# A change to a kernel

A Trainium2 kernel in Tile for eight cores. Each change is traced through the code before it is run; then its result is given, and at the end why.

## The inputs

From the reference program:

~~~python
D_MODEL = 1024
BATCH = 1
SEQ = 512
DEPTH = 2
EPS = 1e-6
D_FF = -(-8 * D_MODEL // (3 * 256)) * 256
POOL_WINDOWS = (2, 4, 8, 16)
POOL_WIDTH = D_MODEL // 2
POOL_GROUP = POOL_WIDTH // len(POOL_WINDOWS)
HGRN_HEADS = 4
HGRN_DK = 128
HGRN_DV = (D_MODEL // 2) // HGRN_HEADS
HGRN_CHUNK = 64
HGRN_KW = HGRN_HEADS * HGRN_DK
HGRN_VW = HGRN_HEADS * HGRN_DV
HYB_IN = POOL_WIDTH + 2 * HGRN_KW + 2 * HGRN_VW
HYB_OUT = POOL_WIDTH + HGRN_VW
DIL_GROUPS = ((128, 1), (512, 4), (2048, 16))
ATT_HEADS_PER_GROUP = 8
ATT_HEAD_DIM = 64
ATT_GROUP_WIDTH = ATT_HEADS_PER_GROUP * ATT_HEAD_DIM
N_ATT_HEADS = len(DIL_GROUPS) * ATT_HEADS_PER_GROUP
ATT_QKV = 3 * len(DIL_GROUPS) * ATT_GROUP_WIDTH
ATT_OUT = ATT_GROUP_WIDTH
REL_BUCKETS = 32
REL_MAX_DIST = 2048
N_HYB = (DEPTH + 1) // 2
N_ATT = DEPTH // 2
kernel_name = 'hybrid_pool_hgrn2_dilated_attn_trunk'
_drawn_inputs = setup_float32
def setup_float32(seed: int = 0) -> dict:
    key = jax.random.key(0)
    ks = jax.random.split(key, 17)
    def nrm(k, shape, scale):
        return jax.random.normal(k, shape, jnp.float32) * scale
    D = D_MODEL
    return {
        'x': nrm(ks[0], (BATCH, SEQ, D), 1.0),
        'c': nrm(ks[1], (BATCH, D), 1.0),
        'ada_w': nrm(ks[2], (DEPTH, 2, D, 3 * D), D ** -0.5),
        'ada_b': nrm(ks[3], (DEPTH, 2, 3 * D), 0.01),
        'norm_pre': 1.0 + nrm(ks[4], (DEPTH, 2, D), 0.1),
        'norm_post': 1.0 + nrm(ks[5], (DEPTH, 2, D), 0.1),
        'ffn_w_in': nrm(ks[6], (DEPTH, D, 2 * D_FF), D ** -0.5),
        'ffn_w_out': nrm(ks[7], (DEPTH, D_FF, D), D_FF ** -0.5),
        'hyb_w_in': nrm(ks[8], (N_HYB, D, HYB_IN), D ** -0.5),
        'hyb_w_out': nrm(ks[9], (N_HYB, HYB_OUT, D), HYB_OUT ** -0.5),
        'pool_w': nrm(ks[10], (N_HYB, len(POOL_WINDOWS), POOL_GROUP, POOL_GROUP), POOL_GROUP ** -0.5),
        'pool_scale': 1.0 + nrm(ks[11], (N_HYB, POOL_WIDTH), 0.1),
        'hgrn_lb_logits': nrm(ks[12], (N_HYB, HGRN_KW), 1.0),
        'hgrn_out_norm': 1.0 + nrm(ks[13], (N_HYB, HGRN_DV), 0.1),
        'att_w_qkv': nrm(ks[14], (N_ATT, D, ATT_QKV), D ** -0.5),
        'att_w_out': nrm(ks[15], (N_ATT, ATT_OUT, D), ATT_OUT ** -0.5),
        'rel_bias': nrm(ks[16], (REL_BUCKETS, N_ATT_HEADS), 0.5),
    }
def setup_float32(seed=0):
    import zlib
    import numpy as np
    out = dict(_drawn_inputs(seed))
    spreads = {}
    factors = {}
    for name, (base, spread) in spreads.items():
        noise = np.random.default_rng([zlib.crc32(name.encode()), seed]).standard_normal(out[name].shape)
        drawn = base * np.exp(spread * noise) if base else spread * noise
        out[name] = __import__('jax').numpy.asarray(drawn.astype(out[name].dtype))
    for name, factor in factors.items():
        out[name] = (out[name] * factor).astype(out[name].dtype)
    return out
def setup_inputs():
    return {k: jnp.asarray(v).astype(jnp.bfloat16) for k, v in setup_float32(0).items()}
~~~

## The kernel

This version passes the check below. Parts that the changes do not touch are left out, as marked.

~~~python
import math
import ml_dtypes
import numpy as np
import concourse.bass as bass
from concourse import mybir
BF = mybir.dt.bfloat16
F32 = mybir.dt.float32
I32 = mybir.dt.int32
U16 = mybir.dt.uint16
AF = mybir.ActivationFunctionType
ALU = mybir.AluOpType
AX = mybir.AxisListType
CORES = ("core_a", "core_b", "hbm")
GROUPS = [list(range(8))]
EPS = 1e-6
NEG = -1e30
POOL_WINDOWS = (2, 4, 8, 16)
def input_shard_spec():
    return {
        "ada_w": (None, None, None, CORES),
        "ada_b": (None, None, CORES),
        "ffn_w_out": (None, CORES, None),
        "pool_w": (None, ("core_a", "core_b"), "hbm", None),
        "pool_scale": (None, ("core_a", "core_b")),
        "hgrn_out_norm": (None, "hbm"),
        "att_w_out": (None, CORES, None),
    }
def _bf(a):
    return np.asarray(a, np.float32).astype(ml_dtypes.bfloat16)
def _tables():
    p = np.arange(128)
    same = (p[:, None] // 64 == p[None, :] // 64) & (p[:, None] % 16 == p[None, :] % 16)
    sel = same.astype(np.float32) / 1024.0
    ident = np.eye(128, dtype=np.float32)
# ... lines 35 to 54 left out
    def bucket(d):
        d = max(d, 0)
        if d < 16:
            return d
        v = np.float32(np.log(np.float32(d) / np.float32(16.0))) / np.float32(math.log(128.0)) * np.float32(16.0)
        return min(16 + int(v), 31)
# ... lines 61 to 68 left out
    onehot = np.zeros((1, 4, 128), np.float32)
# ... lines 70 to 72 left out
ROW = 0.95
class Plan:
    def __init__(self):
        self.free = dict(PE=0.0, DVE=0.0, ACT=0.0, POOL=0.0)
        self.wrote, self.read, self.by = {}, {}, {}
        self.dma = 0.0
        self.fine = set()
        self.alias = {}
        self.sent = 0.0
        self.held = set()
        self.turn = {}
    def key(self, x):
        a = x[:]
        n = a.tensor.name
        k = self.alias.get(n, n)
        return (k, a.offset) if n in self.fine else k
    def slot(self, label, name, bufs, psum):
        if not psum:
            return f"{label}.{name}.{self.turn.get((label, name), 0) % bufs}"
        keys = [f"{label}.{name}.{i}" for i in range(bufs)]
        return min(keys, key=lambda k: (k in self.held, self.read.get(k, (0.0,))[0]))
    def ready(self, tiles):
        t = 0.0
        for x in tiles:
            if isinstance(x, Slots):
                k = self.slot(x.label, x.only, x.bufs, True)
                t = max(t, self.read.get(k, (0.0,))[0] + 0.1, self.wrote.get(k, 0.0))
            else:
                t = max(t, self.wrote.get(self.key(x), 0.0) + 0.15)
        return t
# ... lines 103 to 123 left out
    def load(self, dst, us, at):
        self.dma = max(self.dma, at + 1.2) + us
        k = self.key(dst)
        self.wrote[k], self.by[k] = self.dma + 1.5, "DMA"
    def handshake(self):
        self.free["POOL"] = max(self.free["POOL"], self.sent) + 0.8
    def exchange(self, dst, src, us):
        t = max(self.free["POOL"], self.wrote.get(self.key(src), 0.0) + 0.1) + 0.45
        self.free["POOL"] = t
        self.dma = max(t, self.dma) + us
        self.sent = self.dma
        k = self.key(dst)
        self.wrote[k], self.by[k] = self.dma + 0.2, "DMA"
class Slots:
    def __init__(self, pool, plan, label, bufs, only=None):
        self.pool, self.plan, self.label, self.bufs, self.only = pool, plan, label, bufs, only
    def tile(self, shape, dt, name, **kw):
        t = self.pool.tile(shape, dt, name=name, **kw)
        self.plan.alias[t[:].tensor.name] = self.plan.slot(self.label, name, kw.get("bufs", self.bufs), self.only)
        self.plan.turn[(self.label, name)] = self.plan.turn.get((self.label, name), 0) + 1
        return t
def _cost(eng, fn, out, ins):
# ... lines 146 to 156 left out
    if eng == "DVE":
        return 0.06 + m * (0.00055 if fn in ("tensor_copy", "tensor_scalar", "memset") and m <= 512 and out.dtype == BF else 0.00115)
    if eng == "ACT":
        return 0.06 + m * 0.00084
    return 0.55 if m <= 2 else 0.08 + m * 0.0019
class Eng:
    def __init__(self, real, name, plan):
        self._real, self._name, self._plan = real, name, plan
    def __getattr__(self, fn):
# ... lines 166 to 168 left out
        def call(*args, **kw):
            res = real(*args, **kw)
            aps = [a for a in list(args) + list(kw.values()) if hasattr(a, "tensor")]
            outs, ins = aps[:1], aps[1:]
            if "accum_out" in kw:
                outs.append(kw["accum_out"])
            cost = _cost(self._name, fn, aps[0], ins) + (0.09 if "accum_out" in kw and self._name == "ACT" else 0.0)
            self._plan.op(self._name, cost, outs, ins)
            return res
        return call
def drive(plan, streams, fill):
    live = []
    n = 0
    while live or n < len(streams):
        while n < len(streams):
            live.append([(-1, [], None), n, streams[n]])
            n += 1
        front = plan.free["PE"]
        cand = []
        for e in live:
            (rank, tiles, when), i, g = e
            if callable(when) and not when():
                continue
            cand.append((max(plan.ready(tiles), when if isinstance(when, float) else 0.0, front), rank, i, e))
        urgent = min([c[0] for c in cand if c[1] <= 0.6], default=1e9) - front
        chain = min([c[0] for c in cand if c[1] <= 0.3], default=1e9) - front
        spare = [c for c in cand if not (c[1] == ROW and chain < 1.2) and not (c[1] >= 1.2 and urgent < 0.3)]
        cand = spare or cand
        soon = min(c[0] for c in cand) + 0.3
        t, _, _, e = min((c for c in cand if c[0] <= soon), key=lambda c: (c[1], c[0], c[2]))
        if t > front + 0.2:
            fill(t - front)
# ... lines 201 to 205 left out
def kernel(tc, ins, outs):
    nc = tc.nc
    M = Plan()
    V, S, P, T = (Eng(e, n, M) for e, n in ((nc.vector, "DVE"), (nc.scalar, "ACT"), (nc.gpsimd, "POOL"), (nc.tensor, "PE")))
    SP = nc.sync
    out = outs[0]
    sel_n, ident_n, anti_n, pools_n, m16_n, oh_n, relc_n, onehot_n = _tables()
    pid = nc.sync.partition_id()
    from contextlib import ExitStack
    with ExitStack() as es:
        cp = es.enter_context(tc.sbuf_pool(name="const", bufs=1))
        wk = Slots(es.enter_context(tc.sbuf_pool(name="work", bufs=2)), M, "wk", 2)
        mm = Slots(es.enter_context(tc.psum_pool(name="mm", bufs=3)), M, "mm", 3, "mmt")
        wm = es.enter_context(tc.psum_pool(name="wm", bufs=1))
        yo = Slots(es.enter_context(tc.psum_pool(name="yo", bufs=2)), M, "yo", 2, "yot")
        ch = Slots(es.enter_context(tc.psum_pool(name="ch", bufs=1)), M, "ch", 1)
        es.enter_context(tc.manual_schedule())
        def ctile(shape, dt, name):
            return cp.tile(shape, dt, name=name)
        def inl(arr, name, dt, eng):
            t = nc.inline_tensor(arr, name=name)
            s = ctile(list(arr.shape), dt, name + "_sb")
            eng.dma_start(out=s[:], in_=t[:])
            return s
        ccol = ctile([128, 8], BF, "ccol")
        SP.dma_start(out=ccol[:], in_=ins["c"].rearrange("o (p k) -> p (o k)", p=128))
        adaw = [cp.tile([128, 8, 384], BF, name="adaw", bufs=3) for s in range(3)]
        def adaw_src(s):
            return ins["ada_w"][s // 2, s % 2].rearrange("(p k) n -> p k n", p=128)
        for k in (0, 4):
            SP.dma_start(out=adaw[0][:, k : k + 4, :], in_=adaw_src(0)[:, k : k + 4, :])
        xs = []
        xv = ins["x"][0].rearrange("(h b R t) (q n) -> R h b q t n", h=2, b=2, t=16, q=4)
        for h in range(2):
            xo = ctile([128, 256], BF, f"xo{h}")
            for b in range(2):
                SP.dma_start(out=xo[b * 64 : (b + 1) * 64], in_=xv[bass.ds(pid, 1), h, b].rearrange("o q t n -> (o q) t n"))
            xs.append(xo)
        sel = inl(sel_n, "selc", F32, S)
        ident = inl(_bf(ident_n), "identc", BF, P)
        abc = ctile([128, 3], BF, "abc")
        P.dma_start(out=abc[:], in_=ins["ada_b"][0, 0].rearrange("(j p) -> p j", p=128))
        gcol = ctile([128, 8], BF, "gcol")
        P.dma_start(out=gcol[:], in_=ins["norm_pre"][0, 0].rearrange("(c p) -> p c", p=128))
        onehot = inl(_bf(onehot_n), "onehotc", BF, P)
        selq = inl(_bf(onehot_n[0]), "selqc", BF, P)
        grow = wk.tile([4, 8, 256], BF, name="mall", bufs=1)
        for i, nm in enumerate(("norm_pre", "norm_post")):
            P.dma_start(out=grow[:, i * 4 : i * 4 + 4, :], in_=ins[nm].rearrange("l s (q n) -> q (l s) n", q=4))
        adab = ctile([1, 4, 384], BF, "adab")
        P.dma_start(out=adab[:], in_=ins["ada_b"].rearrange("l s n -> (l s n)").unsqueeze(0).rearrange("o (v n) -> o v n", v=4))
        pw = ctile([64, 128], BF, "pw")
        P.dma_start(out=pw[:], in_=ins["pool_w"][0, 0])
        psc = ctile([128, 1], BF, "psc")
        P.dma_start(out=psc[:], in_=ins["pool_scale"].rearrange("o n -> n o"))
        hgn = ctile([128, 1], BF, "hgn")
        P.dma_start(out=hgn[64:128, :], in_=ins["hgrn_out_norm"].rearrange("o n -> n o"))
        hd = pid // 2
        hyq = ctile([128, 8, 256], BF, "hyq")
        hyv = ctile([128, 8, 256], BF, "hyv")
        hv = ins["hyb_w_in"][0].rearrange("(c p) n -> p c n", p=128)
        m16 = ctile([128, 640], U16, "m16")
# ... lines 268 to 277 left out
        m16t = nc.inline_tensor(m16_n, name="m16c")
        plt = nc.inline_tensor(_bf(pools_n.reshape(4, 128, 384)), name="poolc")
        antit = nc.inline_tensor(_bf(anti_n), name="antic")
        ohtt = nc.inline_tensor(_bf(oh_n), name="ohc")
        rct = nc.inline_tensor(_bf(relc_n), name="relc")
        who = ins["hyb_w_out"][0]
        loads = []
        loaded = {}
        def ld(key, dst, src, us):
            loads.append((key, dst, src, us))
        def hy(a, n, off):
            return hyv[:, :, a - 256 : a - 256 + n], hv[:, :, bass.ds(off, n)]
        SP.dma_start(out=hyq[:, :, 0:128], in_=hv[:, :, bass.ds(hd * 128 + 512, 128)])
        SP.dma_start(out=hyq[:, :, 128:256], in_=hv[:, :, bass.ds(hd * 128 + 1024, 128)])
# ... lines 292 to 297 left out
        def ld_wo():
            ld("wpo", wpo[:], who[bass.ds(hd * 128, 128), :], 0.8)
            ld("wpo", wcat[64:128, :], who[bass.ds(pid * 64 + 512, 64), :], 0.4)
        def ld_ada(s):
            if s == 3:
                adaw.append(None)
            n = 4 if s == 1 else 2
            for k in range(0, 8, n):
                ld(f"adaw{s}", lambda k=k: adaw[s][:, k : k + n, :], adaw_src(s)[:, k : k + n, :], 0.3 * n)
        def ld_ffn(l):
            v = ins["ffn_w_in"][l].rearrange("(c p) n -> p c n", p=128)
            d = 2 if l else 4
            for c in range(0, 8, d):
                for ab in range(2):
                    ld(f"win{l}", win[l][:, c : c + d, ab * 352 : ab * 352 + 352], v[:, c : c + d, bass.ds(pid * 352 + ab * 2816, 352)], 0.275 * d)
            wo = ins["ffn_w_out"][l]
            for c in range(2):
                ld(f"wout{l}", wout[l][:, c, :], wo[c * 128 : (c + 1) * 128, :], 0.8)
            ld(f"wout{l}", wout[l][0:96, 2, :], wo[256:352, :], 0.6)
# ... lines 317 to 329 left out
        ld_ffn(1)
        flags = set()
        def loader():
            left = {}
# ... lines 334 to 336 left out
            for i, (key, dst, src, us) in enumerate(loads):
                if key == "bias" and "late" not in flags:
                    flags.add("late")
                    yield 3, [], M.dma - 1.5
                if callable(dst):
                    if key == "adaw3" and adaw[3] is None:
                        while "rows0" not in flags:
                            yield 3, [], lambda: "rows0" in flags
                        adaw[3] = cp.tile([128, 8, 384], BF, name="adaw", bufs=3)
                    dst = dst()
                if i == 0 or "late" in flags:
                    corner = dst
                    while len(corner.shape) > 2:
                        corner = corner[:, 0]
                    nc.vector.memset(corner[0:1, 0:1], 0.0)
# ... lines 352 to 354 left out
                if left[key] == 0:
                    loaded[key] = True
                yield (0.2, [], M.dma - 1.5) if "late" in flags else (-1, [], None)
        mhalf = ctile([128, 2], F32, "mhalf")
        V.memset(mhalf[:], -0.5)
        def rpow(dst, src, n):
            P.tensor_tensor(dst, src, mhalf[:, 0:n], op=ALU.pow)
        warm_ps = wm.tile([128, 256], F32, name="warm")
        warm_in = ctile([128, 256], BF, "warm_in")
        V.memset(warm_in[:], 0.0)
        def warm(n):
            for _ in range(n):
                T.matmul(warm_ps[:], warm_in[:, 0:128], warm_in[:])
        cth = ctile([128, 8], F32, "cth")
        S.activation(cth[:], ccol[:], AF.Tanh, scale=0.5)
        csl = ctile([128, 8], BF, "csl")
        chf = ctile([128, 8], F32, "chf")
        V.tensor_scalar(chf[:], ccol[:], 0.5, None, op0=ALU.mult)
        V.scalar_tensor_tensor(csl[:], cth[:], 1.0, chf[:], op0=ALU.add, op1=ALU.mult)
        ones1 = ctile([1, 1], BF, "ones1")
        V.memset(ones1[:], 1.0)
        AA, GG, SHX, XE = {}, {}, {}, {}
        def exchange(stream, dst, make, **pat):
            print("XCH", stream, round(M.free["PE"],2))
            with tc.collective(replica_groups=GROUPS, shared_outs=[dst], sems=1, stream=stream) as cc:
                M.handshake()
                src = make()
                inc = cc.remote_dma_broadcast_einops(dst, src, remote_sem=cc.sems[0], **pat)
                cc.wait_inc(cc.sems[0], inc, acquire=[dst])
                M.exchange(dst, src, 0.05 if stream == "m" else 1.46)
        callc = ctile([128, 8, 3], BF, "callc")
        def col_mods():
            pc = mm.tile([128, 512], F32, name="mmt")
            for k in range(8):
                for j in range(3):
                    T.matmul(pc[:, j : j + 1], adaw[0][:, k, j * 128 : (j + 1) * 128], csl[:, k : k + 1], start=(k == 0 and j == 0), stop=(k == 7), skip_group_check=True)
            mc = ctile([128, 3], BF, "mc")
            V.tensor_tensor(mc[:], pc[:, 0:3], abc[:], op=ALU.add)
            return mc[:]
        def x_stats(h):
            sq = wk.tile([128, 256], F32, name="sqs")
            ss = wk.tile([128, 3], F32, name="ss")
            S.activation(sq[:], xs[h][:], AF.Square, accum_out=ss[:, 0:1])
            return ss
        pts = {}
        def first_norm(h, ss):
            st = mm.tile([128, 512], F32, name="mmt")
            T.matmul(st[:, 0:1], sel[:], ss[:, 0:1])
            xe = wk.tile([128, 1], F32, name=f"xe{h}")
            V.tensor_scalar(xe[:], st[:, 0:1], EPS, None, op0=ALU.add)
            r2 = wk.tile([128, 1], F32, name="r2")
            rpow(r2[:], xe[:], 1)
            XE[h] = xe
            hh = wk.tile([128, 256], BF, name="hh")
            V.tensor_scalar(hh[:], xs[h][:], r2[:], None, op0=ALU.mult)
            pt = ch.tile([128, 2, 128], BF, name=f"ch{h}")
            for j in range(2):
                T.transpose(pt[:, j, :], hh[:, j * 128 : (j + 1) * 128], ident[:])
            pts[h] = pt
        def gathered(h, s, make):
            ag = wk.tile([128, 8, 256], BF, name=f"ag{h}", bufs=1)
            exchange(f"s{h}", ag[:], make, repeat="R p f -> S p R f")
            v = ag[:].rearrange("p R (j b q t) -> p j q b R t", j=2, b=2, q=4)
            return v
        def first_apply(h, aac, shc):
            def make():
                hs = wk.tile([128, 256], BF, name="hs")
                hv_ = hs[:].rearrange("p (j b q t) -> p j q b t", j=2, b=2, q=4)
                pv = pts[h][:].rearrange("p j (b q t) -> p j q b t", b=2, q=4)
                for c in range(8):
                    q, j = divmod(c, 2)
                    V.tensor_scalar(hv_[:, j, q], pv[:, j, q], aac[:, c : c + 1], shc[:, c : c + 1], op0=ALU.mult, op1=ALU.add)
                return hs[:]
            return gathered(h, 0, make)
        def chunks_of(v):
            return [v[:, c % 2, c // 2] for c in range(8)]
        def contiguous(v):
            res = []
            for b in range(2):
                hc = wk.tile([128, 4, 2, 8, 16], BF, name=f"hc{b}", bufs=2)
                for j in range(2):
                    if b:
                        S.copy(hc[:, :, j], v[:, j, :, b])
                    else:
                        V.tensor_copy(hc[:, :, j], v[:, j, :, b])
                res.append(hc)
            return res
        def stationary(hc, c, b):
            return hc[b][:].rearrange("p q j R t -> p (q j) (R t)")[:, c]
        gains = ctile([128, 8, 256], BF, "gains")
        def row_product(row, i, s):
            ps = mm.tile([128, 512], F32, name="mmt")
            for k in range(8):
                T.matmul(ps[0:1, 0:384], csl[:, k : k + 1], adaw[s][:, k, :], start=(k == 0), stop=(k == 7))
                if k == 3 and s == 1:
                    yield 1.2, [], None
            V.tensor_tensor(row[:, i * 384 : (i + 1) * 384], ps[0:1, 0:384], adab[:, s, :], op=ALU.add)
            flags.add(f"rows{s}")
            yield 1.5, [], None
        def new_row():
            return wk.tile([1, 768], BF, name="mrow", bufs=1)
        def mod_rows(subs, row):
            for i, s in enumerate(subs):
                if s > 0:
                    yield from wait_load(f"adaw{s}", 1.5)
                    yield ROW if s > 1 else 1.2, [mm], (lambda: ("tail", 0) in hst) if s > 1 else None
                    yield from row_product(row, i, s)
            if subs[0]:
                yield 1.5, [row], lambda: ("ag", 0, 1) in hst
            allr = wk.tile([1, 8, 768], BF, name="mall", bufs=1)
            exchange("m", allr[:], lambda: row[:], repeat="R p f -> S p R f")
            yield 1.2, [allr, mm], lambda: "gains" in flags
            for i, s in enumerate(subs):
                def vec(off, ln, i=i):
                    res = []
                    while ln > 0:
                        R, o = divmod(off, 384)
                        m = min(ln, 384 - o)
                        res.append((allr[0:1, R, i * 384 + o : i * 384 + o + m], m))
                        off += m
                        ln -= m
                    return res
                def spread(base):
                    pa = mm.tile([128, 256], F32, name="mmt")
                    for q in range(4):
                        o = 0
                        for ap, m in vec(base + q * 256, 256):
                            T.matmul(pa[:, o : o + m], onehot[0:1, q, :], ap, start=(q == 0 and o == 0), stop=(q == 3), skip_group_check=True)
                            o += m
                    return pa
                pa = spread(2048)
                gg = ctile([128, 256], BF, f"GG{s}")
                V.tensor_tensor(gg[:], pa[:], gains[:, 4 + s, :], op=ALU.mult)
                GG[s] = gg
                yield 1.2, [mm], None
                if s == 0:
                    continue
                pa = spread(1024)
                aa = ctile([128, 256], F32, f"AA{s}")
                V.scalar_tensor_tensor(aa[:], pa[:], 1.0, gains[:, s, :], op0=ALU.add, op1=ALU.mult)
                yield 1.2, [mm], None
                psh = mm.tile([128, 512], F32, name="mmt")
                for c in range(8):
                    (ap, m), = vec(c * 128, 128)
                    T.matmul(psh[:, c : c + 1], ap, ones1[:])
                shx = ctile([128, 2, 2, 4, 16], BF, f"SHX{s}")
                pv = psh[:, 0:8].rearrange("p (q j) -> p j q", j=2)
                for b in range(2):
                    V.tensor_copy(shx[:, :, b, :, :], pv.unsqueeze(3).broadcast_to([128, 2, 4, 16]))
                AA[s], SHX[s] = aa, shx
                yield 1.2, [mm], None
        def prep_gains():
            yield 1.5, [], 8.0
            for i in (2, 0, 1, 3):
                ps = mm.tile([128, 512], F32, name="mmt")
                T.matmul(ps[:], selq[:], grow[:, 2 * i : 2 * i + 2, :].rearrange("q s n -> q (s n)"))
                S.copy(gains[:, 2 * i : 2 * i + 2, :].rearrange("p s n -> p (s n)"), ps[:])
                yield 1.5, [mm], None
            flags.add("gains")
            yield 1.5, [], None
        def prep_wcat():
            pwt = mm.tile([128, 64], BF, name="mmt")
            T.transpose(pwt[:], pw[:], ident[0:64, 0:64])
            pwts = ctile([128, 64], BF, "pwts")
            V.tensor_copy(pwts[:], pwt[:])
            pscf = ctile([128, 1], F32, "pscf")
# ... lines 521 to 523 left out
            V.tensor_scalar(hgf[64:128, :], hgn[64:128, :], 0.5, None, op0=ALU.mult)
            S.activation(wcat[64:128, :], wcat[64:128, :], AF.Copy, scale=hgf[64:128, :])
            yield 0.9, [wpo, wcat, yo], None
            for n in range(2):
                ps = yo.tile([128, 512], F32, name="yot")
                T.matmul(ps[0:64, :], pwts[:], wpo[:, n * 512 : (n + 1) * 512])
                S.copy(wcat[0:64, n * 512 : (n + 1) * 512], ps[0:64, :])
                yield 0.9, [yo], None
            flags.add("wcat")
            yield 4, [], None
        load_tiles = {"wpo": [wpo, wcat], "bias": [anti, oht, relm]}
        def wait_load(key, rank=4):
            yield rank, load_tiles[key] if key in load_tiles else [adaw[int(key[-1])]], lambda: key in loaded
            flags.add(key)
        def background():
            yield from mod_rows([0, 1], row01)
            yield from mod_rows([2, 3], new_row())
        def bias():
            yield from wait_load("bias")
            yield from prep_bias()
        def fold_out():
            yield from wait_load("wpo", 0.9)
            yield from prep_wcat()
        def chain(h, s, rs):
            yield 0, [rs], lambda: s in GG and (s == 3 or s + 1 in SHX)
            xcur = xs[h]
            py = ch.tile([128, 264], F32, name=f"ch{h}")
            for r in range(8):
                T.matmul(py[:, 0:256], ident[:], rs[:, r, :], start=(r == 0), stop=(r == 7))
            last = s == 3
            sq = wk.tile([128, 256], F32, name="sqs")
            ss = wk.tile([128, 3], F32, name="ss")
            yg = wk.tile([128, 256], F32, name="yg")
            S.activation(sq[:], py[:, 0:256], AF.Square, accum_out=ss[:, 0:1])
            V.tensor_tensor(yg[:], py[:, 0:256], GG[s][:], op=ALU.mult)
            n = 1
            if not last:
                n = 3
                sq2 = wk.tile([128, 256], F32, name="sqs")
                S.activation(sq2[:], yg[:], AF.Square, accum_out=ss[:, 1:2])
                sq3 = wk.tile([128, 256], F32, name="sqd", bufs=1)
# ... lines 565 to 567 left out
            v1 = wk.tile([128, 1], F32, name="v1")
            V.tensor_scalar(v1[:], py[:, 256:257], EPS, None, op0=ALU.add)
            r1 = wk.tile([128, 1], F32, name="r1")
            rpow(r1[:], v1[:], 1)
            yield 0, [r1], None
            xn = wk.tile([128, 256], BF if last else F32, name=f"x{h}{'f' if last else ''}")
            if last:
                V.scalar_tensor_tensor(xn[:], yg[:], r1[:], xcur[:], op0=ALU.mult, op1=ALU.add)
                return xn
            t1 = wk.tile([128, 1], F32, name="t1")
            V.tensor_scalar(t1[:], py[:, 257:258], r1[:], py[:, 258:259], op0=ALU.mult, op1=ALU.add)
            xe = wk.tile([128, 1], F32, name=f"xe{h}")
            V.scalar_tensor_tensor(xe[:], t1[:], r1[:], XE[h][:], op0=ALU.mult, op1=ALU.add)
            XE[h] = xe
            xg = wk.tile([128, 1], F32, name="xg")
            V.tensor_scalar(xg[:], xe[:], EPS, None, op0=ALU.max)
            r2 = wk.tile([128, 1], F32, name="r2")
            rpow(r2[:], xg[:], 1)
            V.scalar_tensor_tensor(xn[:], yg[:], r1[:], xcur[:], op0=ALU.mult, op1=ALU.add)
            xs[h] = xn
            yield 0, [r2], None
            hh = wk.tile([128, 256], BF, name="hh")
            V.scalar_tensor_tensor(hh[:], xn[:], r2[:], AA[s + 1][:], op0=ALU.mult, op1=ALU.mult)
            yield 0, [hh], None
            pt = ch.tile([128, 2, 128], BF, name=f"ch{h}")
            def make():
                for j in range(2):
                    T.transpose(pt[:, j, :], hh[:, j * 128 : (j + 1) * 128], ident[:])
                hs = wk.tile([128, 256], BF, name="hs")
                V.tensor_tensor(hs[:], pt[:].rearrange("p j n -> p (j n)"), SHX[s + 1][:].rearrange("p j b q t -> p (j b q t)"), op=ALU.add)
                return hs[:]
            v = gathered(h, s + 1, make)
            hst[("ag", h, s + 1)] = True
            yield 1, [v], None
            return v
        def scatter(h, units, ysb=None):
            ysb = ysb or wk.tile([128, 8, 256], BF, name=f"ysb{h}", bufs=1)
            rs = wk.tile([128, 8, 256], BF, name=f"rs{h}", bufs=1)
            def make():
                units(ysb)
                return ysb[:]
            exchange(f"s{h}", rs[:], make, rearrange="R (S t) b n -> S (b t) R n")
            return rs
        def evac(ysb, ps, b, n, scale=1.0):
            dst = ysb[:, b * 4 + n * 2 : b * 4 + n * 2 + 2, :].rearrange("p a n -> p (a n)")
            if n == 0:
                S.activation(dst, ps, AF.Copy, scale=scale)
            else:
                V.tensor_scalar(dst, ps, scale, None, op0=ALU.mult)
        def ffn(h, l, v):
            yield 1, [win[l], wout[l], mm], lambda: f"wout{l}" in loaded
            hT = chunks_of(v)
            act = wk.tile([128, 3, 256], BF, name=f"act{h}", bufs=1)
            for m in range(3):
                w = 128 if m < 2 else 96
                ps = mm.tile([128, 2, 256], F32, name="mmt")
                for ab in range(2):
                    for c in range(8):
                        o = ab * 352 + m * 128
                        T.matmul(ps[0:w, ab, :], win[l][:, c, o : o + w], hT[c], start=(c == 0), stop=(c == 7))
                        if c == 3 or (c == 7 and ab == 0):
                            yield 1, [], None
                th = wk.tile([128, 256], F32, name="fth")
                S.activation(th[0:w, :], ps[0:w, 0, :], AF.Tanh, scale=0.5)
                t2 = wk.tile([128, 256], F32, name="ft2")
                V.scalar_tensor_tensor(t2[0:w, :], th[0:w, :], 1.0, ps[0:w, 0, :], op0=ALU.add, op1=ALU.mult)
                V.tensor_tensor(act[0:w, m, :], t2[0:w, :], ps[0:w, 1, :], op=ALU.mult)
                yield (0.8 if m == 2 else 1), ([act, yo] if m == 2 else [mm]), None
            ysb = wk.tile([128, 8, 256], BF, name=f"ysb{h}", bufs=1)
            def piece(ps, b, n, ks):
                for k in ks:
                    kw = 128 if k < 2 else 96
                    T.matmul(ps[:], act[0:kw, k, b * 128 : (b + 1) * 128], wout[l][0:kw, k, n * 512 : (n + 1) * 512], start=(k == 0), stop=(k == 2))
            for n in range(2):
                ps = yo.tile([128, 512], F32, name="yot")
# ... lines 643 to 645 left out
            def units(ysb):
                for n in range(2):
                    ps = mm.tile([128, 512], F32, name="mmt")
                    piece(ps, 1, n, (0, 1, 2))
                    evac(ysb, ps[:], 1, n, 0.5)
            return scatter(h, units, ysb)
        hst = {}
        levels = M.fine
        side = []
        def v_part(h, v, hc, yt, vu):
            yield 0.9, [hyv] + (hc or [v]), lambda: "hyw" in loaded and (h == 0 or len(hst[("vu", 0)]) == 2)
            if h:
                hc = contiguous(v)
                yield 0.9, hc + [yo], None
            for b in range(2):
                ps = yo.tile([128, 512], F32, name="yot")
# ... lines 662 to 670 left out
            pp = mm.tile([128, 2, 64], F32, name="mmt")
# ... lines 672 to 680 left out
        def mixer0(h, v):
            LV = 0.5 + 0.1 * h
            hT = chunks_of(v)
            hc = None if h else contiguous(v)
            qf = mm.tile([128, 2, 256], F32, name="mmt")
# ... lines 686 to 692 left out
            th = wk.tile([128, 2, 256], F32, name="hth", bufs=1)
            S.activation(th[:], qf[:], AF.Tanh, scale=0.5)
            QK = ctile([128, 2, 256], BF, f"QK{h}")
            tot = [wk.tile([128, 256 >> i], F32, name=f"htot{i}", bufs=2) for i in range(8)]
            E = P if h else V
# ... lines 698 to 703 left out
            A = wk.tile([128, 2, 128], BF, name=f"hA{h}", bufs=1)
            A01 = wk.tile([128, 128], BF, name=f"hA01{h}", bufs=1)
            vu, gates = [], []
            hst[("vu", h)] = vu
            yt = wk.tile([128, 2, 128], BF, name="hyt")
            side.append(v_part(h, v, hc, yt, vu))
            yield LV, [QK], (lambda: ("tail", 0) in hst) if h else None
            pd = mm.tile([128, 2, 128], F32, name="mmt")
# ... lines 712 to 718 left out
            lv = ch.tile([128, 2, 2, 64], F32, name=f"ch{h}")
            levels.add(lv[:].tensor.name)
            Kf, Qf = QK[:, 1, :], QK[:, 0, :]
            for li, L in enumerate((1, 2, 4, 8, 16, 32, 64, 128)):
# ... lines 723 to 729 left out
                    def nxt(pl=pl, li=li, L=L):
                        V.copy_predicated(
                            A[:].rearrange("p b (n two l) -> p (b n) two l", two=2, l=L)[:, :, 1, :],
                            m16[:, li * 128 : (li + 1) * 128].rearrange("p (n l) -> p n l", l=L),
                            pl.rearrange("p b (n l) -> p (b n) l", l=L),
                        )
                elif L == 32:
                    pl = mm.tile([128, 2, 128], F32, name="mmt")
# ... lines 738 to 743 left out
                elif L == 64:
                    pl = mm.tile([128, 2, 128], F32, name="mmt")
# ... lines 746 to 748 left out
                else:
                    px = mm.tile([128, 128], F32, name="mmt")
# ... lines 751 to 765 left out
            if h == 1:
                yield LV, [QK], lambda: ("K", 0) in hst
                px = mm.tile([128, 2, 256], F32, name="mmt")
# ... lines 769 to 771 left out
                AX2 = wk.tile([128, 2, 256], BF, name="hAX", bufs=1)
# ... lines 773 to 776 left out
            po = mm.tile([128, 2, 128], F32, name="mmt")
            ss = wk.tile([128, 2], F32, name="hss")
# ... lines 779 to 787 left out
            for b in range(2):
                sq = wk.tile([128, 128], F32, name="hsq")
                S.activation(sq[:], po[:, b, :], AF.Square, accum_out=ss[:, b : b + 1])
            hv1 = wk.tile([128, 2], F32, name="hv1")
            V.tensor_scalar(hv1[:], ss[:], 1.0 / 128.0, EPS, op0=ALU.mult, op1=ALU.add)
            r = wk.tile([128, 2], F32, name="hr")
            rpow(r[:], hv1[:], 2)
            actT = wk.tile([128, 2, 128], BF, name="hactT")
            for b in range(2):
                gth = wk.tile([128, 64], F32, name="gth")
                S.activation(gth[:], vu[b][:, 192:256], AF.Tanh, scale=0.5)
                gt = wk.tile([128, 64], F32, name=f"gate{b}")
# ... lines 800 to 804 left out
            ptp = mm.tile([128, 2, 128], BF, name="mmt")
# ... lines 806 to 809 left out
        def out1(h, lhs, w):
            def units(ysb):
                for b in range(2):
                    for n in range(2):
                        ps = (yo if b == 0 else mm).tile([128, 512], F32, name="yot" if b == 0 else "mmt")
                        T.matmul(ps[:], lhs(b), w[:, n * 512 : (n + 1) * 512])
                        evac(ysb, ps[:], b, n)
            return scatter(h, units)
# ... lines 818 to 820 left out
        TT = ctile([128, 3, 512], BF, "TTb")
        TR = ctile([128, 3, 512], BF, "TRb")
        def prep_bias():
            vd = nc.dram_tensor("vd", [2, 3, 640], BF)
            vr = ctile([3, 2, 640], BF, "vr")
            for o in range(2):
                for a, n in ((0, 512), (512, 128)):
                    ps = mm.tile([128, 512], F32, name="mmt")
                    T.matmul(ps[0:3, 0:n], relm[:], oht[:, o, a : a + n])
                    S.copy(vr[:, o, a : a + n], ps[0:3, 0:n])
                SP.dma_start(out=vd[o], in_=vr[:, o, :])
                yield 4, [], None
            yield 4, [], M.dma + 2.0
            for o, t in ((0, TT), (1, TR)):
                for g in range(3):
                    SP.dma_start(out=t[:, g, :], in_=bass.AP(tensor=vd[o].tensor, offset=o * 1920 + g * 640, ap=[[1, 128], [1, 512]]))
                yield 4, [], M.dma + 1.5
            flags.add("bt")
            yield 4, [], None
        def mixer1(h, v):
            yield 1, [v, TT, TR, wqk, wao], lambda: "bt" in flags and "wao" in loaded
            hT = chunks_of(v)
            hc = contiguous(v)
            t0 = h * 256
            for m in range(3):
                ps = mm.tile([128, 256], F32, name="mmt")
# ... lines 847 to 850 left out
                for idx in (2 * m, 2 * m + 1):
                    hf = idx % 2
                    src = ps[hf * 64 : hf * 64 + 64, :]
                    t, g = divmod(idx, 3)
                    dst = (qa if t == 0 else ka)[0:64, g, t0 : t0 + 256]
                    sc = 0.125 if t == 0 else 1.0
# ... lines 857 to 861 left out
            for b in range(2):
                ps = mm.tile([128, 512], F32, name="mmt")
                for c in range(8):
                    T.matmul(ps[:, 0:192], stationary(hc, c, b), wqk[:, c, 384:576], start=(c == 0), stop=(c == 7))
                S.copy(va[h * 2 + b][:, :, 0:64], ps[:, 0:192].rearrange("p (g e) -> p g e", g=3))
                yield 1, ([qa, ka, mm] if b else [mm]), None
            nms = []
            for bl in range(2):
                b = h * 2 + bl
                m3 = wk.tile([128, 3], F32, name="am3")
                for g in range(3):
                    kb0 = max(0, b - 1) if g == 0 else 0
                    W = 128 * (b + 1 - kb0)
                    ps = mm.tile([128, 512], F32, name="mmt")
                    T.matmul(ps[:, 0:W], anti[:], TR[:, g, 512 - W : 512], start=True, stop=False)
                    T.matmul(ps[:, 0:W], qa[0:64, g, b * 128 : (b + 1) * 128], ka[0:64, g, kb0 * 128 : (b + 1) * 128], start=False, stop=True)
                    V.reduce_max(m3[:, g : g + 1], ps[:, 0:W], axis=AX.X)
                    yield 0.8, [mm], None
                nm = wk.tile([128, 1], BF, name="anm")
                V.tensor_reduce(nm[:], m3[:], axis=AX.X, op=ALU.max, negate=True)
                nms.append(nm)
            yield 0.6, nms + [mm], None
            pr = mm.tile([1, 2, 128], F32, name="mmt")
            for bl in range(2):
                T.matmul(pr[:, bl, :], nms[bl][:], ident[:])
            V.tensor_copy(qa[64:65, :, t0 : t0 + 256], pr[:].rearrange("o b n -> o (b n)").unsqueeze(1).broadcast_to([1, 3, 256]))
            yield 0.7, [qa, mm], None
            units = []
            for kb in range(h * 2 + 2):
                for g in range(3):
                    qb = [b for b in range(h * 2, h * 2 + 2) if b >= kb and (g != 0 or b - kb <= 1)]
                    if qb:
                        units.append((kb, g, qb))
            units.sort(key=lambda u: len(u[2]))
            pend = []
            for i in range(0, len(units), 2):
                grp = units[i : i + 2]
                ps = mm.tile([128, 2, 256], F32, name="mmt")
                PT = wk.tile([128, 2, 256], BF, name="aPT", bufs=6)
                for j, (kb, g, qb) in enumerate(grp):
                    w = 128 * len(qb)
                    d0 = (qb[0] - kb) * 128
                    T.matmul(ps[:, j, 0:w], anti[:], TT[:, g, d0 : d0 + w], start=True, stop=False)
                    T.matmul(ps[:, j, 0:w], ka[:, g, kb * 128 : (kb + 1) * 128], qa[:, g, qb[0] * 128 : qb[0] * 128 + w], start=False, stop=True)
                ws = [128 * len(u[2]) for u in grp]
                if len(grp) == 2 and ws[0] == ws[1]:
                    S.activation(PT[:, :, 0 : ws[0]], ps[:, :, 0 : ws[0]], AF.Exp)
                else:
                    for j in range(len(grp)):
                        S.activation(PT[:, j, 0 : ws[j]], ps[:, j, 0 : ws[j]], AF.Exp)
                for j, (kb, g, qb) in enumerate(grp):
                    for bi, b in enumerate(qb):
                        pend.append((b - h * 2, PT[:, j, bi * 128 : (bi + 1) * 128], va[kb][:, g, :]))
                yield 0.7, ([mm] if i + 2 < len(units) else [PT, yo]), None
            oT = wk.tile([64, 2, 128], BF, name="aoT")
            po = yo.tile([128, 2, 65], F32, name="yot")
            ons = []
            for bl in range(2):
                mine = [p for p in pend if p[0] == bl]
                for i, (_, pt_, v_) in enumerate(mine):
                    T.matmul(po[:, bl, :], pt_, v_, start=(i == 0), stop=(i == len(mine) - 1))
            rl = wk.tile([128, 2], F32, name="arl")
            V.reciprocal(rl[:].unsqueeze(2), po[:, :, 64:65])
            for bl in range(2):
                on = wk.tile([128, 64], BF, name="aon")
                V.tensor_scalar(on[:], po[:, bl, 0:64], rl[:, bl : bl + 1], None, op0=ALU.mult)
                ons.append(on)
            yield 0.3, ons + [mm], None
            ptp = mm.tile([64, 2, 128], BF, name="mmt")
            for bl in range(2):
                T.transpose(ptp[:, bl, :], ons[bl][:], ident[:])
            S.copy(oT[:], ptp[:])
            return out1(h, lambda b: oT[:, b, :], wao)
        first = {}
        def half(h):
            v = first[h]
            yield 1, [v], None
            for s, fn in enumerate((mixer0, lambda h, v: ffn(h, 0, v), mixer1, lambda h, v: ffn(h, 1, v))):
                rs = yield from fn(h, v)
                v = yield from chain(h, s, rs)
            fo = wk.tile([128, 8, 256], BF, name=f"rs{h}", bufs=1)
            exchange(f"s{h}", fo[:], lambda: v[:], repeat="R (b t) n -> S (R t) b n", sizes=dict(t=16))
            SP.dma_start(
                out=out[0, h * 256 : (h + 1) * 256, :].rearrange("(b p) d -> p b d", b=2),
                in_=fo[:].rearrange("p (b q) n -> p b (q n)", b=2),
            )
        sss = [x_stats(h) for h in range(2)]
        first_norm(0, sss[0])
        exchange("m", callc[:], col_mods, repeat="R p f -> S p R f")
        first_norm(1, sss[1])
        cm = callc[:].rearrange("p R j -> p (R j)")
        aac = ctile([128, 8], F32, "aac")
        V.scalar_tensor_tensor(aac[:], cm[:, 8:16], 1.0, gcol[:], op0=ALU.add, op1=ALU.mult)
        shc = ctile([128, 8], F32, "shc")
        V.tensor_copy(shc[:], cm[:, 0:8])
        first[0] = first_apply(0, aac, shc)
        first[1] = first_apply(1, aac, shc)
        P.memset(ka[64:65, :, :], 1.0)
        for i in range(4):
            P.memset(va[i][:, :, 64:65], 1.0)
        row01 = new_row()
        for _ in row_product(row01, 0, 0):
            pass
        warm(4)
        M.dma = 4.5
        for e in M.free:
            M.free[e] = 0.0
        M.free["PE"] = 1.0
        for h in range(2):
            M.wrote[M.key(first[h])] = 2.2 + 1.8 * h
        side += [loader(), half(0), half(1), fold_out(), background(), prep_gains(), bias()]
        drive(M, side, lambda dt: warm(min(16, int((dt - 0.05) * 4.3))))
~~~

## The check

Each version is built for the chip and then run in the instruction-level simulator with its race detector on. The run must end, and the outputs must be finite and agree with the reference within bounds. A version can fail by a data race, a semaphore race, a deadlock, NaN or inf, wrong values, a read of memory that it has not written, or a refusal by the build. The simulator fills memory that was never written with NaN and refuses most reads of bytes that still belong to an earlier tile. Tile gives a tile its slot at its first write; tiles of one tag take their slots in the order in which the code first writes them, while other ready work may be reordered; a deadlock over slots is found when the kernel is built. The race detector takes semaphore waits and drains, with what follows from them, as order. Queue order serves between TensorE's matmuls and transposes, except in the row-tile case below; on another engine it does not order a compute instruction's write after an earlier compute instruction's read, whatever the distance. It also counts as data races, when nothing orders them, two engines on one PSUM bank and 32-partition quadrant, reads included; two matmuls from different row tiles of one tiling mode into one bank and quadrant; and two Pool instructions in which different Q7 cores both read or both write the same 16 partitions, the cores being counted from each operand's start partition. A wait on an engine's compute instruction covers its earlier compute instructions. Most reads of SBUF or PSUM bytes last written under another tensor's name are refused, padding included.

## Change 1, to the kernel above

~~~diff
--- before.py
+++ after.py
@@ -247,9 +247,8 @@
         P.dma_start(out=abc[:], in_=ins["ada_b"][0, 0].rearrange("(j p) -> p j", p=128))
         gcol = ctile([128, 8], BF, "gcol")
         P.dma_start(out=gcol[:], in_=ins["norm_pre"][0, 0].rearrange("(c p) -> p c", p=128))
-        onehot = inl(_bf(onehot_n), "onehotc", BF, P)
         selq = inl(_bf(onehot_n[0]), "selqc", BF, P)
-        grow = wk.tile([4, 8, 256], BF, name="mall", bufs=1)
+        grow = ctile([4, 8, 256], BF, "grow")
         for i, nm in enumerate(("norm_pre", "norm_post")):
             P.dma_start(out=grow[:, i * 4 : i * 4 + 4, :], in_=ins[nm].rearrange("l s (q n) -> q (l s) n", q=4))
         adab = ctile([1, 4, 384], BF, "adab")
@@ -442,67 +441,59 @@
         def stationary(hc, c, b):
             return hc[b][:].rearrange("p q j R t -> p (q j) (R t)")[:, c]
         gains = ctile([128, 8, 256], BF, "gains")
-        def row_product(row, i, s):
+        def col_product(mc, i, s):
             ps = mm.tile([128, 512], F32, name="mmt")
             for k in range(8):
-                T.matmul(ps[0:1, 0:384], csl[:, k : k + 1], adaw[s][:, k, :], start=(k == 0), stop=(k == 7))
-                if k == 3 and s == 1:
-                    yield 1.2, [], None
-            V.tensor_tensor(row[:, i * 384 : (i + 1) * 384], ps[0:1, 0:384], adab[:, s, :], op=ALU.add)
+                for j in range(3):
+                    T.matmul(ps[:, j : j + 1], adaw[s][:, k, j * 128 : (j + 1) * 128], csl[:, k : k + 1], start=(k == 0 and j == 0), stop=False, skip_group_check=True)
+            for j in range(3):
+                T.matmul(ps[:, j : j + 1], adab[:, s, j * 128 : (j + 1) * 128], ones1[:], start=False, stop=True, skip_group_check=True)
+            V.tensor_copy(mc[:, i * 3 : i * 3 + 3], ps[:, 0:3])
             flags.add(f"rows{s}")
-            yield 1.5, [], None
-        def new_row():
-            return wk.tile([1, 768], BF, name="mrow", bufs=1)
-        def mod_rows(subs, row):
-            for i, s in enumerate(subs):
-                if s > 0:
-                    yield from wait_load(f"adaw{s}", 1.5)
-                    yield ROW if s > 1 else 1.2, [mm], (lambda: ("tail", 0) in hst) if s > 1 else None
-                    yield from row_product(row, i, s)
-            if subs[0]:
-                yield 1.5, [row], lambda: ("ag", 0, 1) in hst
-            allr = wk.tile([1, 8, 768], BF, name="mall", bufs=1)
-            exchange("m", allr[:], lambda: row[:], repeat="R p f -> S p R f")
-            yield 1.2, [allr, mm], lambda: "gains" in flags
-            for i, s in enumerate(subs):
-                def vec(off, ln, i=i):
-                    res = []
-                    while ln > 0:
-                        R, o = divmod(off, 384)
-                        m = min(ln, 384 - o)
-                        res.append((allr[0:1, R, i * 384 + o : i * 384 + o + m], m))
-                        off += m
-                        ln -= m
-                    return res
-                def spread(base):
-                    pa = mm.tile([128, 256], F32, name="mmt")
-                    for q in range(4):
-                        o = 0
-                        for ap, m in vec(base + q * 256, 256):
-                            T.matmul(pa[:, o : o + m], onehot[0:1, q, :], ap, start=(q == 0 and o == 0), stop=(q == 3), skip_group_check=True)
-                            o += m
-                    return pa
-                pa = spread(2048)
-                gg = ctile([128, 256], BF, f"GG{s}")
-                V.tensor_tensor(gg[:], pa[:], gains[:, 4 + s, :], op=ALU.mult)
-                GG[s] = gg
-                yield 1.2, [mm], None
-                if s == 0:
-                    continue
-                pa = spread(1024)
+        def over_tokens(cols, X, copy):
+            for b in range(2):
+                copy(X[:, :, b, :, :], cols.rearrange("p (q j) -> p j q", j=2).unsqueeze(3).broadcast_to([128, 2, 4, 16]))
+        def spread(X):
+            pa = mm.tile([128, 256], F32, name="mmt")
+            for j in range(2):
+                T.matmul(pa[:, j * 128 : (j + 1) * 128], X[:, j].rearrange("p b q t -> p (b q t)"), ident[:])
+            return pa
+        def expand(s, cols, full=True):
+            X = wk.tile([128, 2, 2, 4, 16], BF, name="xg", bufs=1)
+            over_tokens(cols[:, 16:24], X, S.copy)
+            if full:
+                Y = wk.tile([128, 2, 2, 4, 16], BF, name="xa", bufs=1)
+                over_tokens(cols[:, 8:16], Y, S.copy)
+                shx = ctile([128, 2, 2, 4, 16], BF, f"SHX{s}")
+                over_tokens(cols[:, 0:8], shx, V.tensor_copy)
+            yield 1.2, [X, mm], lambda: "gains" in flags
+            pa = spread(X)
+            gg = ctile([128, 256], BF, f"GG{s}")
+            V.tensor_tensor(gg[:], pa[:], gains[:, 4 + s, :], op=ALU.mult)
+            GG[s] = gg
+            if full:
+                yield 1.2, [Y, mm], None
+                pa = spread(Y)
                 aa = ctile([128, 256], F32, f"AA{s}")
                 V.scalar_tensor_tensor(aa[:], pa[:], 1.0, gains[:, s, :], op0=ALU.add, op1=ALU.mult)
-                yield 1.2, [mm], None
-                psh = mm.tile([128, 512], F32, name="mmt")
-                for c in range(8):
-                    (ap, m), = vec(c * 128, 128)
-                    T.matmul(psh[:, c : c + 1], ap, ones1[:])
-                shx = ctile([128, 2, 2, 4, 16], BF, f"SHX{s}")
-                pv = psh[:, 0:8].rearrange("p (q j) -> p j q", j=2)
-                for b in range(2):
-                    V.tensor_copy(shx[:, :, b, :, :], pv.unsqueeze(3).broadcast_to([128, 2, 4, 16]))
                 AA[s], SHX[s] = aa, shx
-                yield 1.2, [mm], None
+            yield 1.2, [mm], None
+        def mod_cols(subs):
+            n = len(subs)
+            mc = ctile([128, 3 * n], BF, f"mc{subs[0]}")
+            for i, s in enumerate(subs):
+                yield from wait_load(f"adaw{s}", 1.5)
+                yield ROW if s > 1 else 1.2, [mm], (lambda: ("tail", 0) in hst) if s > 1 else None
+                col_product(mc, i, s)
+            if subs[0] > 1:
+                yield 1.5, [mc], lambda: ("ag", 0, 1) in hst
+            allc = ctile([128, 8, 3 * n], BF, f"allc{subs[0]}")
+            exchange("m", allc[:], lambda: mc[:], repeat="R p f -> S p R f")
+            yield 1.2, [allc], lambda: "gains" in flags
+            for i, s in enumerate(subs):
+                cols = ctile([128, 24], BF, f"cols{s}")
+                V.tensor_copy(cols[:].rearrange("p (R j) -> p R j", j=3), allc[:, :, 3 * i : 3 * i + 3])
+                yield from expand(s, cols[:])
         def prep_gains():
             yield 1.5, [], 8.0
             for i in (2, 0, 1, 3):
@@ -536,8 +527,10 @@
             yield rank, load_tiles[key] if key in load_tiles else [adaw[int(key[-1])]], lambda: key in loaded
             flags.add(key)
         def background():
-            yield from mod_rows([0, 1], row01)
-            yield from mod_rows([2, 3], new_row())
+            yield 1.2, [mm], lambda: "gains" in flags
+            yield from expand(0, cm, False)
+            yield from mod_cols([1])
+            yield from mod_cols([2, 3])
         def bias():
             yield from wait_load("bias")
             yield from prep_bias()
@@ -959,10 +952,8 @@
         P.memset(ka[64:65, :, :], 1.0)
         for i in range(4):
             P.memset(va[i][:, :, 64:65], 1.0)
-        row01 = new_row()
-        for _ in row_product(row01, 0, 0):
-            pass
-        warm(4)
+        flags.add("rows0")
+        warm(14)
         M.dma = 4.5
         for e in M.free:
             M.free[e] = 0.0
~~~

### Trace

1. Hunks in order.
 - Setup: `onehot` and its DMA go. `grow` moves from the `wk` tag "mall" to its own const tile of 4096 B.
 - Modulation: `row_product`, `new_row` and `mod_rows` go, and the tags "mrow" and "mall" with them. `col_product`, `over_tokens`, `spread`, `expand` and `mod_cols` arrive, with `wk` tags "xg" (bufs=1) and "xa" (bufs=1) and const tiles mc1, mc2, allc1, allc2, cols1 to cols3. They use PSUM tag "mmt" and stream "m".
 - `background` takes s=0 from `cm`, then `[1]`, then `[2, 3]`.
 - Before `drive`: `flags.add("rows0")` and `warm(14)` replace the first row product.

2. `col_product` values. `adaw[s][:, k, j*128:(j+1)*128]` is [128,128] stationary and `csl[:, k:k+1]` is [128,1] moving, so column j of `ps` receives chunk j of the core's 384 columns. Row index p*8+k matches the `(p k)` layout of `ccol`. The bias matmul has `adab[:, s, j*128...]` as [1,128] and `ones1` as [1,1], giving [128,1]. ones1 is memset at setup, and adab is filled by its DMA. All operands are bf16, in SBUF, from partition 0.

3. Do the written-bits hold? Only k=0, j=0 has start, which by the Trainium skill's PSUM page clears the bits of the whole bank in the written quadrants. At k=0, j=1 and j=2 find clear bits and overwrite. At k=4 all three columns add; at k=7 likewise. The three K=1 matmuls then add, with start=False. No later start falls in the group, so no partial sum is lost.

4. Is K=1 after K=128 a row-tile conflict? The K=1 matmuls all start at partition 0, so they share one row tile. The K=128 ones use the full array, a different tiling mode, so this is not a pair of different row tiles of one mode. The skill also says that matmuls complete in program order. Closed.

5. Exchange. `mc1` is [128,3] and `allc1` [128,8,3], the shapes already used for `callc`; `mc2` is [128,6] and `allc2` [128,8,6]. The pattern "R p f -> S p R f" fits both. Every column of mc is written: i=0 writes 0:3, i=1 writes 3:6. Stream "m" still carries three exchanges in the same program on every core, each with its own collective block and `cc.wait_inc(..., acquire=[dst])`. Each destination is a separate const tile, so no peer writes over an older tile there.

6. Column order. Core R, column j is chunk 3R+j of 24. `cols[:].rearrange("p (R j) -> p R j", j=3)` stores precisely that. Shift is 0:8, scale 8:16 and gate 16:24. For s=0, `cm` has the same order, with `abc` already added. `cm` is assigned before `drive` first enters `background`, so the closure resolves.

7. `over_tokens` and `spread`. Chunk c = 2q+j becomes X[p, j, b, q, t] for b=0 and b=1, so all 256 elements are written. With X[:, j] stationary and `ident` moving, output [m, n] is X[n, j, m] where m = b*64+q*16+t. That is the partition layout of `xo`, and the column j*128+n within quarter q is feature q*256+j*128+n. The old gate and scale images agree. The second j starts a new group in the bank: its start clears bits but not data, and the first group is finished. Closed by the data surviving.

8. SHX and the other operands. `shx[:, :, b, :, :]` gets both b from VectorE, and the chain reads it flattened as "p (j b q t)", like the transposed tile. ScalarE reads and writes SBUF for X and Y, and VectorE takes one PSUM input with `gains`. No two-PSUM instruction appears.

9. Generator order. Can `drive` starve? s=0 waits for "gains", which `prep_gains` sets after four trips. `expand(1)` publishes `SHX[1]`; then chain(0,0) can run and set `("ag",0,1)`, which `[2, 3]` awaits. Neither needs the other's later part. "rows0" is set before drive, so the loader may allocate adaw[3]; the old slot's printed readers are `col_mods` matmuls, already issued. Other waits in left-out loader and drive lines are not judged.

10. PSUM slots. The old `row_product(1)` held an "mmt" slot across a yield; `col_product` and `spread` hold none, since the VectorE read follows in the same segment. No new held slot can close a cycle on "mmt".

11. Name clash. `chain` already has `xg = wk.tile([128, 1], F32, name="xg")` with the default two buffers, while `expand` asks for tag "xg" with bufs=1. Sizes may differ under a tag, as the slot takes the maximum, and both tiles are fully written before being read. The printed lines do not settle how unequal bufs are reconciled.

12. Could the shared tag deadlock? The s=0 and s=1 X tiles are released before any chain reaches xg, because chain(h,0) needs `SHX[1]`, set after both spreads. For s=2, chain(1,0) might write xg between X and `spread(X)`. With two slots that single xg takes the other slot and nothing blocks. For s=3, chain(h,1) is the only candidate chain, since chain(h,2) needs `SHX[3]`; its two halves are far apart. With one slot, VectorE would wait for a spread later in PE order, and a transpose placed before it would close a cycle. That needs a narrow interleaving that the printed part of `drive` does not establish. This remains open as a risk.

13. Gains and space. `grow` is written by its two DMAs on all four partitions and eight rows under its new name before `prep_gains` reads. Removing "mall" (12288 B), "mrow" (1536 B) and `onehot` (1024 B) outweighs 4096 B plus roughly 1.5 KiB, so space shrinks. Printed uses of `onehot` are all removed. `warm(14)` adds TensorE matmuls into `warm_ps` alone.

14. Weighing: arithmetic, PSUM bits, layout and exchange all hold. The riskiest access is X under tag "xg"; given separate slots, `yield 1.2, [X, mm]` followed by `spread(X)` closes its use, and `s + 1 in SHX` keeps most chains away. A build refusal over unequal bufs, or a slot deadlock, is the remaining doubt. The forecast is a pass.

Verdict before the run: it passes the check (chance of passing: 64 in 100).

### Result

The version was refused by the build.

~~~text
AssertionError: In a pool, same tags must have the same bufs, align_bytes and offset, but bufs 2 != 1 or align_bytes 32 != 32 or offset None != None for xg
~~~

## Trying a fix

Step 11 of the trace met this clash and left it open. In the message, `bufs 2` is the pool default of chain's `xg` [128, 1], and `1` is `bufs=1` asked for by `expand`, both under tag xg of the `work` pool. A tag of its own for the gate tile cures it; `xa` is used nowhere else in print.

~~~diff
--- before.py
+++ after.py
@@ -460,5 +460,5 @@
             return pa
         def expand(s, cols, full=True):
-            X = wk.tile([128, 2, 2, 4, 16], BF, name="xg", bufs=1)
+            X = wk.tile([128, 2, 2, 4, 16], BF, name="xgate", bufs=1)
             over_tokens(cols[:, 16:24], X, S.copy)
             if full:
~~~

With tag `xgate` the gate tile has one slot, and chain's `xg` keeps two of its own, so every tag has one bufs value and step 12's shared-slot cycle is gone. The new slot takes 512 B per partition, while the tag xg shrinks by more. Each X is read by `spread` before the next `expand` writes it. What remains is a hidden second fault, in left-out uses of `onehot` or in the changed order of `drive`. Chance of passing: 80 in 100.

The patched version passed the check.

The run confirms the repair: the patched version passes the check; it was not run on a chip. It cures the fault by giving each tile its own tag, adds no order and gives up no part of the change. The forecast's "while the tag xg shrinks by more" compares with a version that never built. Against the kernel before the change, tag xg keeps its size and X's 512 B are new.

## Why change 1 failed

The builder asserts that one tag in a pool keeps the same bufs, align_bytes and offset; the rule comes from the message. `Slots.tile` forwards name and keywords to one pool, so a literal name in `expand` meets the same name in `chain`. The differing shapes are not the complaint. Before the change only `chain` used this tag in print, always with the pool default.

On a chip. The build refuses this version, so no program exists and nothing reaches a chip.

The trace in hindsight. Step 11 found the clash and then left it: "The printed lines do not settle how unequal bufs are reconciled." It assumed that some reconciliation exists. No printed line supports one; in the kernel before the change the printed uses of a repeated tag agree in bufs, for example "ysb{h}" with `bufs=1` in both `scatter` and `ffn`, and "adaw" with `bufs=3` at both calls. The clash is decided while building, ahead of any interleaving in step 12.

Step 12 reasoned about one slot or two, a program that the build never produces. Step 14 named the refusal as a doubt yet forecast a pass.

Step 4 called the K=1 matmuls "a different tiling mode" from the K=128 ones; no printed line settles that, though the patched version kept those matmuls and passed. Step 12 also called `chain(h,1)` the only candidate chain for s=3, but no printed condition ends `chain(1,0)` before then.

To carry over. When a change adds a pool tile, search the same pool for its tag, names built from format strings and functions that the change does not touch included, and compare the effective bufs, align_bytes and offset, with the default filled in where none is passed.
